# A change to a kernel

A Trainium2 kernel in raw Bass. Each change is traced through the code before it is run; then its result is given, and at the end why.

## The inputs

From the reference program:

~~~python
D_MODEL = 1024
BATCH = 1
SEQ = 256
DEPTH = 2
N_MEM = 256
D_FF = 2816
EPS = 1e-6
GLA_HEADS = 4
GLA_DK = D_MODEL // 2 // GLA_HEADS
GLA_DV = D_MODEL // GLA_HEADS
GLA_GATE_RANK = 16
GLA_GATE_TAU = 16.0
GLA_CHUNK = 64
MLA_HEADS = 8
MLA_Q_RANK = 384
MLA_KV_RANK = 256
MLA_NOPE = 128
MLA_ROPE = 64
MLA_DV = 128
ROPE_BASE = 10000.0
Q_BLOCK = 128
MEM_HEADS = 4
MEM_DH = 128
MEM_Q_WIDTH = MEM_HEADS * MEM_DH
MIX_WIDTH = D_MODEL + MEM_Q_WIDTH
GLA_WIDTHS = (GLA_HEADS * GLA_DK, GLA_HEADS * GLA_DK, GLA_HEADS * GLA_DV,
              GLA_GATE_RANK, GLA_HEADS * GLA_DV, MEM_Q_WIDTH)
GLA_IN = sum(GLA_WIDTHS)
GLA_SPLITS = tuple(int(c) for c in np.cumsum(GLA_WIDTHS)[:-1])
MLA_WIDTHS = (MLA_Q_RANK, MLA_KV_RANK, MLA_ROPE, MEM_Q_WIDTH)
MLA_IN = sum(MLA_WIDTHS)
MLA_SPLITS = tuple(int(c) for c in np.cumsum(MLA_WIDTHS)[:-1])
N_GLA = (DEPTH + 1) // 2
N_MLA = DEPTH // 2
HEAD_DIM = 64
N_TOK_HEADS = 12
N_KV_HEADS = 3
GQA_GROUP = N_TOK_HEADS // N_KV_HEADS
def setup_inputs(seed=0):
    out = dict(first_inputs(seed))
    for name, value in second_inputs(seed + 1).items():
        if name != "x":
            out[name + "_2"] = value
    return out
def setup_inputs(seed=0):
    import zlib
    import numpy as np
    out = dict(_drawn_inputs(seed))
    spreads = {}
    factors = {'ffn1_norm': 2.892,
     'ffn2_norm': 3.92,
     'mem_norm': 8.0,
     'memq_norm': 8.0,
     'memk_norm': 8.0,
     'gla_out_norm': 4.428,
     'mla_q_norm': 8.0,
     'mla_kv_norm': 7.179,
     'mla_qn_norm': 8.0,
     'mla_qr_norm': 8.0,
     'mla_kn_norm': 8.0,
     'mla_kr_norm': 8.0,
     'mem_norm_g_2': 6.487,
     'g_mix_post_2': 20.883,
     'attn_sink_2': 64.0,
     'qk_norm_g_2': 38.906,
     'g_ffn_pre_2': 10.334,
     'g_ffn_post_2': 22.27}
    for name, (base, spread) in spreads.items():
        noise = np.random.default_rng([zlib.crc32(name.encode()), seed]).standard_normal(out[name].shape)
        drawn = base * np.exp(spread * noise) if base else spread * noise
        out[name] = __import__('jax').numpy.asarray(drawn.astype(out[name].dtype))
    for name, factor in factors.items():
        out[name] = (out[name] * factor).astype(out[name].dtype)
    return out
~~~

## The kernel

This version passes the check below. Parts that the changes do not touch are left out, as marked.

~~~python
from contextlib import ExitStack
import numpy as np
import concourse.bass as bass
from concourse import mybir
ALU = mybir.AluOpType
ACT = mybir.ActivationFunctionType
F32 = mybir.dt.float32
F32R = mybir.dt.float32r
BF16 = mybir.dt.bfloat16
U32 = mybir.dt.uint32
AX_X = mybir.AxisListType.X
P = 128
S = 256
TT = S // P
D = 1024
KD = D // P
# ... lines 17 to 19 left out
EPS = 1e-6
NB = 4
# ... lines 22 to 28 stand in the diff
HSLOT = [4, 5, 6, 7, 12, 13, 14, 15, 8, 9, 10, 11]
def in_units(tiles):
    return [tiles[a:a + PER] for a in range(0, len(tiles), PER)]
PLAN = {"half": in_units([(d, c) for d in range(KD) for c in range(CH)]),
        "add": in_units([(d, k) for d in range(4) for k in range(8)]
                        + [(d, k) for d in range(4) for k in range(8, MIX)]
                        + [(d, k) for d in range(4, KD) for k in range(MIX)])}
LANDS = {end: [max(j for j, unit in enumerate(plan) if d in [t[0] for t in unit]) for d in range(KD)]
# ... lines 37 to 42 left out
GH, GDK, GDV, GC, GTAU, GRANK = 4, 128, 256, 64, 16.0, 16
MH, NOPE, ROPE, MDV, QR, KVR = 8, 128, 64, 128, 384, 256
XH, XD = 4, 128
CW = QR + KVR + ROPE
CQ = 512
QH, KH, HD = 12, 3, 64
# ... lines 49 to 53 left out
ORDER_MLA = [8, 9, 10, 11] + list(range(8))
# ... lines 55 to 57 left out
WIDE, CROSSED = ((0, 1), (2, 3)), ((4, 5), (0, 1))
NARROW, LOWER, MIDDLE, UPPER = ((4,), (5,)), ((0,), (1,)), ((2,), (3,)), ((6,), (7,))
TURNED = {"fpost0": (4, 5, 6, 7), "post1": (6, 7, 0, 1), "fpost1": (6, 7, 0, 1)}
BANKS = 4
MEM_SLOT = 8
MEMORY = range(MEM_SLOT, MEM_SLOT + KD)
MASKED = -1e30
HALF = [slice(0, 512), slice(512, D)]
def rotation(pos, dims, theta):
    inv = (1.0 / theta ** (np.arange(0, dims, 2, dtype=np.float32) / np.float32(dims))).astype(np.float32)
# ... lines 68 to 89 left out
    at, n = {}, 0
    for name, a in parts.items():
        at[name] = (n, n + a.shape[1])
        n += a.shape[1]
    return at, np.concatenate([np.asarray(a, np.float32) for a in parts.values()], 1)
# ... lines 95 to 104 left out
ROW_AT = {"qr": 0, "kr": 64, "qk": 128, "sink": 256}
# ... lines 106 to 125 left out
    at, col, index = {}, 0, {"act": 0, "dve": 0, "fold": 0}
    for n, (name, who, cols, mean) in enumerate(s):
        index[who] += 1
        at[name] = (n + 1, index[who], who, col, cols, mean)
        col += cols
    return at, col
STAT, STAT_W = statistics()
SQUARED = {name: TT * (n + 1) for n, name in enumerate(("memq0", "memq1", "memk1", "kn", "qn", "qr", "bq"))}
QUERY_SCALE = {"memq0": (XH, XD ** -0.5), "memq1": (XH, XD ** -0.5), "qn": (MH, (NOPE + ROPE) ** -0.5),
               "bq": (QH, HD ** -0.5)}
# ... lines 136 to 158 left out
    def rows(self, m, per=1):
# ... lines 160 to 246 left out
def build(nc, units, x_in, mem_in, mem2_in, const_in, gain_in, row_in, alpha_in, out):
    NU = units.shape[0]
    with ExitStack() as ctx:
# ... lines 250 to 253 left out
        ps = ctx.enter_context(nc.psum_tensor("ps", [P, 8, 512], F32))
# ... lines 255 to 259 left out
        rows = sb("rows", [P, TT, D])
        junk = sb("junk", [P, QR])
        acts = sb("acts", [P, 16, 2, S], F32R)
        act_hi, act_lo = acts[:, :, 0, :], acts[:, :, 1, :]
# ... lines 264 to 267 left out
        prob = sb("prob", [P, NB, TT, S])
        probT = rows[:, 0, :].rearrange("p (k t s) -> p k t s", k=2, t=TT)
        kmT = sb("kmT", [P, 4, S])
        vm = sb("vm", [P, TT, 512])
# ... lines 272 to 287 left out
        minus_sink = sb("minus_sink", [P, QH])
# ... lines 289 to 292 left out
        top = sb("top", [P, NB, TT])
        total = sb("total", [P, NB, TT])
        inv = sb("inv", [P, NB, TT])
        es = sb("es", [P, NB, TT])
# ... lines 297 to 299 left out
        ident = constant("ident")
# ... lines 301 to 320 left out
        scale_ready = sem("scale_ready")
# ... lines 322 to 341 left out
        turned = sem("turned")
        turn_hi = sem("turn_hi")
        turn_taken = sem("turn_taken")
        evac_act = sem("evac_act")
        evac_dve = sem("evac_dve")
# ... lines 347 to 357 left out
        score_done = sem("score_done")
        top_ready = sem("top_ready")
        exp_done = sem("exp_done")
        prob_ready = sem("prob_ready")
        probT_done = sem("probT_done")
        probT_ready = sem("probT_ready")
        head_done = sem("head_done")
        head_hi = sem("head_hi")
        head_lo = sem("head_lo")
# ... lines 367 to 401 left out
        m_k, m_v, m_qn = (arena3(at, TT, 1024) for at in (M_K, M_V, M_QN))
        m_qr = arena3(M_QR, TT, MH * ROPE)
# ... lines 404 to 409 left out
        square_q = vm
# ... lines 411 to 433 left out
        def memory_jobs(i):
            return [dict(q=[qmT[:, h, t * P:(t + 1) * P] for t in range(TT)], k=kmT[:, h, :], more=None,
                         v=[vm[:, t, h * XD:(h + 1) * XD] for t in range(TT)],
                         rows=(0, XD), kt=(ORDER_GLA, ORDER_MLA)[i].index(8 + h), causal=False, mask=None, sink=None,
                         rms=(f"memq{i}", h))
                    for h in range(XH)]
        def mla_jobs():
            jobs = []
            for h in range(MH):
                jobs.append(dict(q=[m_k[:, t, h * P:(h + 1) * P] for t in range(TT)], k=m_kT[:, h, :],
                                 more=([m_qrT[:, h // 2, t * P:(t + 1) * P] for t in range(TT)], m_krTs[h % 2]),
                                 v=[m_v[:, t, h * MDV:(h + 1) * MDV] for t in range(TT)], rows=(0, MDV),
                                 kt=ORDER_MLA.index(h),
                                 causal=True, mask=constant("causal"), sink=None, rms=("qn", h)))
            return jobs
# ... lines 449 to 477 left out
        def keys_of(job, t):
            return (t + 1) * P if job["causal"] else S
        def scores_of(job, j, t):
            at = S * (1 - t if job["causal"] else t)
            return ps[:, j % NB, at:at + keys_of(job, t)]
        def queries_of(job, k):
            return slice(k * P, S) if job["causal"] else slice(0, S)
        def query_scale(job):
            name, h = job["rms"]
            return stat(name, means).rearrange("p (t h) -> p t h", t=TT)[:, :, h]
        def head_out(j, a, m):
            return ps[a:a + m, 6 + j % 2, 0:S]
# ... lines 490 to 493 left out
        def turn_tiles(src, n, width=P):
# ... lines 495 to 668 left out
        def _(act):
            class Stages:
# ... lines 671 to 673 left out
                def step(self, ins):
                    ins.then_inc(act_step, 1)
                    self.steps += 1
                    act.wait_ge(act_step, self.steps)
# ... lines 678 to 680 left out
                def split(self, n):
                    for _ in range(n):
                        u = self.u
                        if u >= NU:
                            return
                        act.wait_ge(raw_landed[u % RAW], 16 * (u // RAW + 1))
                        if u >= RING:
                            act.wait_ge(unit_used, u - RING + 1)
                        nc.scalar.activation(whi[:, u % RING, :], raw[:, u % RAW, :], ACT.Copy).then_inc(hi_ready, 1)
                        self.u += 1
# ... lines 691 to 712 left out
                def high(self, src, at, k):
                    nc.scalar.activation(act_hi[:, k, :], src, ACT.Copy, scale=gain[:, at:at + 1]).then_inc(norm_hi, 1)
# ... lines 715 to 721 left out
                def bank_squares(self, src, here, beside={}):
# ... lines 723 to 725 left out
                    for b in range(BANKS):
                        here(b)
                        nc.scalar.activation(sq[:, b], src(b), ACT.Square).then_inc(square_ready, 1)
# ... lines 729 to 741 left out
                def take(self, dsts):
                    for pair in pairs(dsts):
                        self.g += 1
                        act.wait_ge(turned, self.g)
                        for n, (d, col) in enumerate(pair):
                            src = ps[:, 6 + (self.g - 1) % 2, n * S:(n + 1) * S].rearrange("p (t s) -> p t s", t=TT)
                            scale = 1.0 if col is None else gain[:, col:col + 1]
                            ins = nc.scalar.activation(d, src, ACT.Copy, scale=scale)
                        ins.then_inc(turn_taken, 1)
                def take_key_halves(self):
# ... lines 752 to 754 left out
                    for e, dst in enumerate(m_krTs):
                        own = slice(ROPE * e, ROPE * (e + 1))
                        ins = nc.scalar.activation(dst[own, :], ps[own, 6 + (self.g - 1) % 2, 0:S], ACT.Copy)
                    ins.then_inc(turn_taken, 1)
                def evacuate(self, units_, dst, banks, name):
                    self.projected(units_)
                    act.wait_ge(rstd_ready, STAT[name][0])
# ... lines 762 to 770 stand in the diff
                def norm_beside_keys(self, name, g, k0, m):
                    self.prepared = False
                    self.split(4)
                    self.evacuate(4, km, NARROW, f"mem{m}")
# ... lines 775 to 785 left out
                def ffn(self, name, g, k, end, m=None, low=None):
# ... lines 787 to 796 left out
                    def chunk(c):
# ... lines 798 to 806 left out
                        nc.scalar.activation(hids[:, c, 0, :], hid[:, c % 2, :], ACT.Copy).then_inc(hid_hi_ready, 1)
# ... lines 808 to 890 left out
                def gla(self):
# ... lines 892 to 900 left out
                    nc.scalar.activation(at_arena(G_Q, 1024), ps[:, 0:2, :].rearrange("p a b -> p (a b)"), ACT.Copy,
                                         scale=GDK ** -0.5).then_inc(q_out, 1)
# ... lines 903 to 906 left out
                    for dst, src, sc in ((G_QI, G_A, 1), (G_KJ, G_A, -1), (G_QX, G_B, 1), (G_KD, G_C, 1)):
                        nc.scalar.activation(at_arena(dst, 1024), at_arena(src, 1024), ACT.Exp,
                                             scale=sc / GTAU).then_inc(gla_act, 1)
# ... lines 910 to 917 left out
                    act.wait_ge(evac_dve, self.ea)
                    act.wait_ge(evac_act, self.ea)
                    nc.scalar.activation(at_arena(G_R, 2048), at_arena(G_R, 2048), ACT.Silu).then_inc(gla_act, 1)
                    self.split(2)
                    for t in range(TT):
                        act.wait_ge(gla_pe, 6 + t)
                        for h in range(GH):
                            n = STAT[f"gla{t}"][3] + h
# ... lines 926 to 937 stand in the diff
                    self.squares_of(square_q, qm)
                    self.split(2)
                    self.take([(by_tile(qmT[:, h, :]), GAIN_AT["memq_norm"] + 1) for h in range(XH)])
# ... lines 941 to 948 left out
                    act.wait_ge(evac_dve, self.ea)
                    act.wait_ge(evac_act, self.ea)
# ... lines 951 to 961 left out
                    self.squares_of(rows, m_k)
                    self.split(3)
                    self.evacuate(3, m_qn, CROSSED, "cq")
                    self.split(1)
                    act.wait_ge(ss_dve, STAT["kn"][1])
                    self.squares_of(rows, m_qn)
# ... lines 968 to 978 stand in the diff
                    at = GAIN_AT["mla_qn_norm"]
                    self.take([(m_k[:, :, h * P:(h + 1) * P], at) for h in range(MH)])
                    self.split(1)
                    self.g += 2
# ... lines 983 to 989 stand in the diff
                    if b == 1:
                        self.take([(kmT[:, 2 + k, :], None) for k in range(2)])
                    self.evacuate(8, b_p[:, :, 0:QKW], WIDE, rms)
                    if b == 1:
                        self.squares_of(rows, b_p[:, :, 0:QKW])
# ... lines 995 to 1009 left out
                def pair_attention(self, jobs, values):
                    n, base = len(jobs) // 2, self.pairs
                    for s in range(n + 4):
                        if s == 2:
                            values()
                        if 3 <= s < n + 3:
                            p = s - 3
                            act.wait_ge(pair_turned, base + p + 1)
                            if p >= 1:
                                act.wait_ge(pair_out, base + p)
# ... lines 1020 to 1022 left out
                        if 1 <= s <= n:
                            p = s - 1
                            act.wait_ge(pair_top, base + p + 1)
                            if p >= 2:
                                act.wait_ge(pair_turned, base + p - 1)
                            for e in range(2):
# ... lines 1029 to 1031 left out
                                for t in range(TT):
                                    scale = HD ** -0.5 if job["rms"] is None else query_scale(job)[:, t:t + 1]
                                    ins = nc.scalar.activation(prob[:, j, t, :], ps[:, j, t * S:(t + 1) * S], ACT.Exp,
                                                               scale=scale, bias=top[:, j, t:t + 1],
                                                               accum_out=total[:, j, t:t + 1])
                            ins.then_inc(pair_exp, 1)
                        if s >= n + 4 - AHEAD:
# ... lines 1039 to 1083 stand in the diff
        def _(dve):
            V = nc.vector
            class Stages:
                u = used = g = th = ea = xs = ends = gu = jobs = steps = his = cols = spreads = sums_ = turns = squares = 0
                halves = 0
                prepared = False
                def step(self, ins):
                    ins.then_inc(dve_step, 1)
                    self.steps += 1
                    dve.wait_ge(dve_step, self.steps)
# ... lines 1094 to 1096 left out
                def split(self, n):
                    for _ in range(n):
                        u = self.u
                        if u >= NU:
                            return
                        dve.wait_ge(hi_ready, u + 1)
                        V.tensor_tensor(wlo[:, u % RING, :], raw[:, u % RAW, :], whi[:, u % RING, :].bitcast(F32),
                                        ALU.subtract).then_inc(lo_ready, 1)
                        self.u += 1
                def take_lo(self, gains, dst):
                    for pair in pairs(list(enumerate(gains))):
# ... lines 1108 to 1110 left out
                        for n, (k, col) in enumerate(pair):
                            src = ps[:, 6 + (self.g - 1) % 2, n * S:(n + 1) * S]
# ... lines 1113 to 1117 left out
                def take(self, dsts):
                    for pair in pairs(dsts):
                        self.g += 1
                        dve.wait_ge(turned, self.g)
                        for n, (d, col) in enumerate(pair):
                            src = ps[:, 6 + (self.g - 1) % 2, n * S:(n + 1) * S]
# ... lines 1124 to 1168 left out
                def evacuate(self, units_, dst, banks, name):
                    self.projected(units_)
                    dve.wait_ge(rstd_ready, STAT[name][0])
                    V.tensor_scalar(dst[:, 1, :], filled(banks[1], dst.shape[-1]), stat(name)[:, 1:2], None, ALU.mult
                                    ).then_inc(evac_dve, 1)
                    self.ea += 1
# ... lines 1175 to 1337 left out
                def gla(self):
                    dve.wait_ge(params_landed, 48)
                    V.tensor_scalar(minus_sink[:], row[:, ROW_AT["sink"]:ROW_AT["sink"] + QH], -1.0, None, ALU.mult)
# ... lines 1341 to 1390 left out
                    for e in range(2):
                        r = slice(e * GC, (e + 1) * GC)
                        mask = constant("tril")[r].bitcast(U32).unsqueeze(1).to_broadcast([GC, 8, GC])
# ... lines 1394 to 1422 left out
                    for t in range(TT):
# ... lines 1424 to 1428 left out
                                                         scalar=rstd[:, col + h:col + h + 1],
                                                         in1=g_r[:, t, w], op0=ALU.mult, op1=ALU.mult)
# ... lines 1431 to 1442 stand in the diff
                    a, b, c, d = (y.rearrange("p (t h c) -> p t h c", t=TT, h=heads) for y in tmp(n))
                    tabs = [y.unsqueeze(2).to_broadcast([P, TT, heads, half]) for y in tables]
# ... lines 1445 to 1452 left out
                def mla(self):
# ... lines 1454 to 1470 left out
                    dve.wait_ge(evac_act, self.ea)
                    dve.wait_ge(evac_dve, self.ea)
# ... lines 1473 to 1496 left out
                    self.evacuate(3, m_qn, CROSSED, "cq")
                    self.split(1)
                    kn = m_k.rearrange("p t (h w) -> p t h w", h=MH)
                    self.scale_heads("kn", kn, kn, MH, NOPE).then_inc(rows_ready, 1)
# ... lines 1501 to 1510 stand in the diff
                    self.evacuate(2, m_v, CROSSED, "ckv")
                    self.split(2)
# ... lines 1513 to 1515 left out
                    V.tensor_tensor(v[:, :, :, 0, :], a, b_, ALU.subtract)
                    self.step(V.tensor_tensor(v[:, :, :, 1, :], c, d, ALU.add))
                    dve.wait_ge(ratio_ready, 2)
                    qr = m_qr.rearrange("p t (h w) -> p t h w", h=MH)
# ... lines 1520 to 1528 stand in the diff
                    if b == 1:
                        self.tables(b_tab, "cos_b", "sin_b", (ROW_AT["qk"], ROW_AT["qk"] + HD))
                        self.split(4)
                        self.mean(rms, 5)
# ... lines 1533 to 1539 left out
                    dve.wait_ge(evac_dve, self.ea)
                    dve.wait_ge(evac_act, self.ea)
# ... lines 1542 to 1585 left out
                def pair_attention(self, jobs, values):
                    n, base = len(jobs) // 2, self.pairs
                    for s in range(n + 4):
                        if s == 2:
                            values()
                        if 2 <= s < n + 2:
                            p, job = s - 2, jobs[2 * s - 4]
                            dve.wait_ge(pair_exp, base + p + 1)
                            if job["sink"] is not None:
                                self.step(V.tensor_tensor(of_pair(total, p), of_pair(total, p), of_pair(es, p), ALU.add))
                            if p >= 2:
                                dve.wait_ge(pair_prob, base + p - 1)
# ... lines 1598 to 1601 left out
                        if s < n:
                            p, job = s, jobs[2 * s]
                            dve.wait_ge(pair_scored, base + p + 1)
                            self.step(V.tensor_reduce(of_pair(top, p), pair_scores(p), AX_X, ALU.max))
                            if job["rms"] is not None:
                                name, h = job["rms"]
                                dve.wait_ge(scale_ready, list(QUERY_SCALE).index(name) + 1)
                                scale = stat(name, means).rearrange("p (t h) -> p h t", t=TT)[:, h:h + 2, :]
# ... lines 1610 to 1620 left out
                        if s >= 4:
                            p, kt = s - 4, jobs[2 * s - 8]["kt"]
                            dve.wait_ge(pair_out, base + p + 1)
                            o = ps[:, 6 + p % 2, 0:S]
                            V.tensor_copy(act_hi[:, kt, :], o).then_inc(pair_hi, 1)
                            dve.wait_ge(pair_hi, base + p + 1)
                            V.tensor_tensor(act_lo[:, kt, :], o, act_hi[:, kt, :].bitcast(F32), ALU.subtract
# ... lines 1628 to 1682 stand in the diff
        def _(pe):
            T = nc.tensor
            class Stages:
                u = g = ea = xs = gu = jobs = row_sets = diags = spreads = folds = his = outs = 0
# ... lines 1687 to 1697 left out
                def evacuated(self):
                    if self.ea:
                        pe.wait_ge(evac_act, self.ea)
                        pe.wait_ge(evac_dve, self.ea)
# ... lines 1702 to 1714 left out
                def all_taken(self):
                    pe.wait_ge(turn_taken, self.g)
# ... lines 1717 to 1725 left out
                def spread(self, bank):
# ... lines 1727 to 1729 left out
                    T.matmul(ps[:, bank, 0:S], ones[:], diag, start=True, stop=True).then_inc(spread_done, 1)
# ... lines 1731 to 1733 left out
                def project(self, kts, width, banks, per=1, between={}, taken=True, fresh=False):
                    if taken:
                        self.all_taken()
                    for k in range(len(kts)):
                        if k in between:
                            between[k]()
                        if fresh:
                            self.his += 1
                            pe.wait_ge(norm_hi, self.his)
                        self.row_tile(kts, k, width, banks, per, fresh)
                    self.ea += 1
                    for t in range(TT):
                        for b in banks[t]:
                            self.owner[b] = ((evac_act, evac_dve)[t], self.ea)
# ... lines 1748 to 1994 left out
                def out_tile(self, k):
                    if self.order is ORDER_GQA:
                        self.sum_rows(*self.head(k), k == 0, k == len(self.order) - 1)
                    else:
                        self.tiles_unit("add", k, self.mixed)
# ... lines 2000 to 2014 left out
                def gla(self):
# ... lines 2016 to 2076 left out
                    beside = {2 * n + 1: lambda n=n: added(n) for n in range(3)}
                    self.project(range(KD), 1024, WIDE, between=beside, taken=False)
                    def read():
# ... lines 2080 to 2082 left out
                        for t in range(TT):
                            for h in range(GH):
# ... lines 2085 to 2087 left out
                                for m, (q, n) in enumerate(states):
                                    ins = T.matmul(ps_y[:, t, w], q, g_state[:, h, n, :], start=False,
                                                   stop=m == len(states) - 1)
                            ins.then_inc(gla_pe, 1)
                    pe.wait_ge(gla_dve, 11)
                    def first_scores():
# ... lines 2094 to 2107 stand in the diff
                    queries = self.ea
                    pe.wait_ge(mean_cols, STAT["mix1"][1])
                    def memory_queries():
                        pe.wait_ge(evac_act, queries)
                        pe.wait_ge(evac_dve, queries)
# ... lines 2113 to 2115 left out
                    def latents(k):
                        pe.wait_ge(evac_act, self.latents_at + k)
                        pe.wait_ge(evac_dve, self.latents_at + k)
# ... lines 2119 to 2140 left out
                    def first_scores():
# ... lines 2142 to 2144 left out
                    self.project(MEMORY, 512, NARROW, 2, taken=False,
                                 between={1: keys, 4: position_free_queries, 5: first_scores, 7: rotated_queries})
                    self.order = ORDER_MLA
                    self.attention(memory_jobs(1) + mla_jobs(), XH)
                def gqa(self, b):
                    jobs = gqa_jobs(b)
                    def memory_queries():
                        pe.wait_ge(evac_act, queries)
                        pe.wait_ge(evac_dve, queries)
# ... lines 2154 to 2204 left out
                def pair_attention(self, jobs):
# ... lines 2206 to 2208 left out
                    for s in range(2, n + 3):
                        if s < n:
                            pe.wait_ge(pair_exp, base + s - 1)
# ... lines 2212 to 2214 left out
                        if s == n:
                            pe.wait_ge(pair_exp, base + n - 1)
                            head = self.head(0)
                            self.sum_rows(*head, True, False, (0,))
                        if s < n + 2:
                            p = s - 2
                            pe.wait_ge(pair_prob, base + p + 1)
                            if p >= 1:
                                pe.wait_ge(pair_copied, base + p)
# ... lines 2224 to 2229 left out
                        if s >= 3:
                            p = s - 3
                            pe.wait_ge(pair_copied, base + p + 1)
                            if p >= 2:
                                pe.wait_ge(pair_lo, base + p - 1)
# ... lines 2235 to 2240 left out
                        if s == n:
                            pe.wait_ge(pair_exp, base + n)
# ... lines 2243 to 2247 left out
                def scores_of_jobs(self, jobs, some):
                    for j in some:
                        job = jobs[j]
                        for t in range(TT):
                            n_keys = keys_of(job, t)
                            scores = scores_of(job, j, t)
                            ins = T.matmul(scores, job["q"][t], job["k"][:, 0:n_keys], start=True,
                                           stop=job["more"] is None)
                            if job["more"] is not None:
# ... lines 2257 to 2303 stand in the diff
def kernel(**inputs):
    import concourse.bacc as _bacc
# ... lines 2306 to 2314 left out
    rows = np.concatenate([w["mla_qr_norm"].ravel(), w["mla_kr_norm"].ravel(), w["qk_norm_g_2"][0][:, AXIAL].ravel(),
                           w["attn_sink_2"].ravel()])[None]
# ... lines 2317 to 2330 left out
~~~

## The check

Each version is built for the chip and then run in the instruction-level simulator with its race detector on. The run must end, and the outputs must be finite and agree with the reference within bounds. A version can fail by a data race, a semaphore race, a deadlock, NaN or inf, wrong values, a read of memory that it has not written, or a refusal by the build. The simulator fills memory that was never written with NaN and refuses most reads of bytes that still belong to an earlier tile. The race detector takes semaphore waits and drains, with what follows from them, as order. Queue order serves between TensorE's matmuls and transposes, except in the row-tile case below; on another engine it does not order a compute instruction's write after an earlier compute instruction's read, whatever the distance. It also counts as data races, when nothing orders them, two engines on one PSUM bank and 32-partition quadrant, reads included; two matmuls from different row tiles of one tiling mode into one bank and quadrant; and two Pool instructions in which different Q7 cores both read or both write the same 16 partitions, the cores being counted from each operand's start partition. A wait on an engine's compute instruction covers its earlier compute instructions. Most reads of SBUF or PSUM bytes last written under another tensor's name are refused, padding included.

## Change 1, to the kernel above

~~~diff
--- before.py
+++ after.py
@@ -22,7 +22,7 @@
 RAW, RING, LEAD = 6, 6, 4
 DRAIN = 3
 IDLE = 14
-BESIDE = {1: (0, 4), 2: (4, 6), 3: (6, 8)}
+SCORES_AHEAD = 1
 ARENA_AT = 184192
 PER = UNIT // P
 MIX = 12
@@ -762,9 +762,9 @@
                     nc.scalar.activation(dst[:, 0, :], filled(banks[0], dst.shape[-1]), ACT.Copy,
                                          scale=stat(name)[:, 0:1]).then_inc(evac_act, 1)
                     self.ea += 1
-                def squares_of(self, dst, src):
-                    act.wait_ge(evac_dve, self.ea)
-                    act.wait_ge(evac_act, self.ea)
+                def squares_of(self, dst, src, at=None):
+                    act.wait_ge(evac_dve, at or self.ea)
+                    act.wait_ge(evac_act, at or self.ea)
                     for t in range(TT):
                         nc.scalar.activation(dst[:, t, 0:src.shape[-1]], src[:, t, :], ACT.Square
                                              ).then_inc(squared, 1)
@@ -926,12 +926,28 @@
                             self.square(ps_y[:, t, h * GDV:(h + 1) * GDV], sums[:, n:n + 1], h == GH - 1)
                     self.split(1)
                     at = GAIN_AT["gla_out_norm"]
-                    def beside(s):
-                        if s == 2:
-                            self.evacuate(4, vm, NARROW, "mem0")
-                        a, b = BESIDE[s]
+                    jobs = memory_jobs(0)
+                    def gated(a, b):
                         self.take_hi([at + k % 2 for k in range(a, b)], HSLOT[a])
-                    self.attention(memory_jobs(0), {s: lambda s=s: beside(s) for s in BESIDE})
+                    gated(0, 4)
+                    self.exps(jobs, 0)
+                    self.exps(jobs, 1)
+                    self.evacuate(4, vm, NARROW, "mem0")
+                    gated(4, 8)
+                    self.copied(jobs, 0)
+                    self.copied(jobs, 1)
+                    self.exps(jobs, 2)
+                    self.exps(jobs, 3)
+                    self.split(1)
+                    self.head_high(jobs, 0)
+                    self.head_high(jobs, 1)
+                    self.split(1)
+                    self.copied(jobs, 2)
+                    self.copied(jobs, 3)
+                    self.split(1)
+                    self.head_high(jobs, 2)
+                    self.head_high(jobs, 3)
+                    self.jobs += XH
                 def mla(self):
                     self.split(4)
                     self.evacuate(4, qm, NARROW, "mix1")
@@ -968,11 +984,12 @@
                     self.take([(kmT[:, h, :], GAIN_AT["memk_norm"] + 1) for h in range(XH)])
                     self.split(1)
                     self.evacuate(2, m_qr, MIDDLE, "cq")
-                    self.split(1)
+                    self.split(2)
+                    after_queries = self.ea
+                    self.evacuate(2, m_v, CROSSED, "ckv")
                     act.wait_ge(ss_dve, STAT["memk1"][1])
-                    self.squares_of(square_q, m_qr)
-                    self.split(2)
-                    self.evacuate(2, m_v, CROSSED, "ckv")
+                    self.squares_of(square_q, m_qr, after_queries)
+                    self.split(1)
                     self.take_key_halves()
                     self.take([(by_tile(m_kT[:, h, :]), GAIN_AT["mla_kn_norm"]) for h in range(MH)])
                     self.split(2)
@@ -983,7 +1000,7 @@
                     def values():
                         self.evacuate(4, vm, NARROW, "mem1")
                         self.split(1)
-                    self.attention(memory_jobs(1) + mla_jobs(), {2: values})
+                    self.attention(memory_jobs(1) + mla_jobs(), {4: values})
                 def gqa(self, b):
                     rms = f"pre{b}"
                     self.split(8)
@@ -1039,45 +1056,45 @@
                             self.split(1)
                     self.pairs += n
                 pairs = 0
+                def exps(self, jobs, j):
+                    job = jobs[j]
+                    act.wait_ge(top_ready, self.jobs + j + 1)
+                    for t in range(TT):
+                        n_keys = keys_of(job, t)
+                        scale = HD ** -0.5 if job["rms"] is None else query_scale(job)[:, t:t + 1]
+                        ins = nc.scalar.activation(prob[:, j % NB, t, 0:n_keys], scores_of(job, j, t), ACT.Exp,
+                                                   scale=scale, bias=top[:, j % NB, t:t + 1],
+                                                   accum_out=total[:, j % NB, t:t + 1])
+                    ins.then_inc(exp_done, 1)
+                def copied(self, jobs, j):
+                    act.wait_ge(probT_done, self.jobs + j + 1)
+                    if jobs[j]["causal"]:
+                        for k in range(TT):
+                            q = queries_of(jobs[j], k)
+                            ins = nc.scalar.activation(probT[:, j % 2, k, q],
+                                                       ps[:, 4 + j % 2, k * S + q.start:k * S + q.stop], ACT.Copy)
+                    else:
+                        ins = nc.scalar.activation(probT[:, j % 2, :, :].rearrange("p k q -> p (k q)"),
+                                                   ps[:, 4 + j % 2, :], ACT.Copy)
+                    ins.then_inc(probT_ready, 1)
+                def head_high(self, jobs, j):
+                    a, m = jobs[j]["rows"]
+                    act.wait_ge(head_done, self.jobs + j + 1)
+                    nc.scalar.activation(act_hi[a:a + m, HSLOT[jobs[j]["kt"]], :], head_out(j, a, m), ACT.Copy
+                                         ).then_inc(head_hi, 1)
                 def attention(self, jobs, beside={}):
-                    n, base = len(jobs), self.jobs
+                    n = len(jobs)
                     for s in range(n + 5):
                         if 1 <= s <= n:
-                            j, job = s - 1, jobs[s - 1]
-                            act.wait_ge(top_ready, base + j + 1)
-                            for t in range(TT):
-                                n_keys = keys_of(job, t)
-                                if job["sink"] is not None and t == 0:
-                                    nc.scalar.activation(es[:, j % NB, :], top[:, j % NB, :], ACT.Exp, bias=job["sink"])
-                                src = scores_of(job, j, t)
-                                scale = HD ** -0.5 if job["rms"] is None else query_scale(job)[:, t:t + 1]
-                                ins = nc.scalar.activation(prob[:, j % NB, t, 0:n_keys], src, ACT.Exp, scale=scale,
-                                                           bias=top[:, j % NB, t:t + 1],
-                                                           accum_out=total[:, j % NB, t:t + 1])
-                            ins.then_inc(exp_done, 1)
+                            self.exps(jobs, s - 1)
                         if s in beside:
                             beside[s]()
                         if 4 <= s < n + 4:
-                            j = s - 4
-                            act.wait_ge(probT_done, base + j + 1)
-                            if jobs[j]["causal"]:
-                                for k in range(TT):
-                                    q = queries_of(jobs[j], k)
-                                    ins = nc.scalar.activation(probT[:, j % 2, k, q],
-                                                               ps[:, 4 + j % 2, k * S + q.start:k * S + q.stop],
-                                                               ACT.Copy)
-                            else:
-                                ins = nc.scalar.activation(probT[:, j % 2, :, :].rearrange("p k q -> p (k q)"),
-                                                           ps[:, 4 + j % 2, :], ACT.Copy)
-                            ins.then_inc(probT_ready, 1)
+                            self.copied(jobs, s - 4)
                         if s >= n + 5 - AHEAD:
                             self.split(1)
                         if s >= 5:
-                            j, job = s - 5, jobs[s - 5]
-                            a, m = job["rows"]
-                            act.wait_ge(head_done, base + j + 1)
-                            nc.scalar.activation(act_hi[a:a + m, HSLOT[job["kt"]], :], head_out(j, a, m),
-                                                 ACT.Copy).then_inc(head_hi, 1)
+                            self.head_high(jobs, s - 5)
                     self.jobs += n
             model(Stages())
         @block.vector
@@ -1431,12 +1448,27 @@
                         ins.then_inc(rows_ready, 1)
                     self.split(1)
                     at = GAIN_AT["gla_out_norm"]
-                    def beside(s):
-                        a, b = BESIDE[s]
+                    jobs = memory_jobs(0)
+                    def gated(a, b):
                         self.take_lo([at + k % 2 for k in range(a, b)], HSLOT[a])
-                        if s == 1:
-                            self.evacuate(4, vm, NARROW, "mem0")
-                    self.attention(memory_jobs(0), {s: lambda s=s: beside(s) for s in BESIDE})
+                    self.tops(jobs, 0)
+                    self.tops(jobs, 1)
+                    gated(0, 4)
+                    self.scaled(jobs, 0)
+                    self.scaled(jobs, 1)
+                    self.evacuate(4, vm, NARROW, "mem0")
+                    gated(4, 8)
+                    self.tops(jobs, 2)
+                    self.tops(jobs, 3)
+                    self.scaled(jobs, 2)
+                    self.scaled(jobs, 3)
+                    self.split(1)
+                    self.head_low(jobs, 0)
+                    self.head_low(jobs, 1)
+                    self.split(2)
+                    self.head_low(jobs, 2)
+                    self.head_low(jobs, 3)
+                    self.jobs += XH
                 def rotate(self, v, tables, tmp, before_write=None):
                     heads, half = v.shape[2], v.shape[4]
                     n = TT * heads * half
@@ -1501,10 +1533,9 @@
                     self.g += 2
                     self.split(1)
                     self.evacuate(2, m_qr, MIDDLE, "cq")
-                    self.split(1)
+                    self.split(2)
                     dve.wait_ge(squared, SQUARED["qn"])
                     self.sums_of("qn", rows, MH)
-                    self.split(1)
                     dve.wait_ge(squared, SQUARED["qr"])
                     self.sums_of("qr", square_q, MH)
                     self.split(2)
@@ -1520,9 +1551,8 @@
                     self.scale_heads("qr", qr, qr, MH, ROPE).then_inc(rows_ready, 1)
                     def values():
                         self.take([(m_qrT[:, h, :], None) for h in range(MH // 2)])
-                        self.split(1)
                         self.evacuate(4, vm, NARROW, "mem1")
-                        self.split(1)
+                        self.split(2)
                     self.attention(memory_jobs(1) + mla_jobs(), {3: values})
                 def gqa(self, b):
                     rms = f"pre{b}"
@@ -1628,55 +1658,48 @@
                                             ).then_inc(pair_lo, 1)
                     self.pairs += n
                 pairs = 0
+                def tops(self, jobs, j):
+                    job = jobs[j]
+                    dve.wait_ge(score_done, self.jobs + j + 1)
+                    if job["mask"] is not None:
+                        middle = ps[:, j % NB, P:3 * P]
+                        self.step(V.tensor_tensor(middle, middle, job["mask"], ALU.add))
+                    if job["causal"]:
+                        for t in range(TT):
+                            ins = V.tensor_reduce(inv[:, j % NB, t:t + 1], scores_of(job, j, t), AX_X, ALU.max)
+                    else:
+                        ins = V.tensor_reduce(inv[:, j % NB, :],
+                                              ps[:, j % NB, :].rearrange("p (t k) -> p t k", t=TT), AX_X, ALU.max)
+                    self.step(ins)
+                    dve.wait_ge(scale_ready, list(QUERY_SCALE).index(job["rms"][0]) + 1)
+                    V.scalar_tensor_tensor(out=top[:, j % NB, :], in0=inv[:, j % NB, :], scalar=-1.0,
+                                           in1=query_scale(job), op0=ALU.mult, op1=ALU.mult).then_inc(top_ready, 1)
+                def scaled(self, jobs, j):
+                    dve.wait_ge(exp_done, self.jobs + j + 1)
+                    self.step(V.reciprocal(inv[:, j % NB, :], total[:, j % NB, :]))
+                    for t in range(TT):
+                        p_ = prob[:, j % NB, t, 0:keys_of(jobs[j], t)]
+                        ins = V.tensor_scalar(p_, p_, inv[:, j % NB, t:t + 1], None, ALU.mult)
+                    ins.then_inc(prob_ready, 1)
+                def head_low(self, jobs, j):
+                    a, m = jobs[j]["rows"]
+                    slot = HSLOT[jobs[j]["kt"]]
+                    dve.wait_ge(head_hi, self.jobs + j + 1)
+                    V.tensor_tensor(act_lo[a:a + m, slot, :], head_out(j, a, m), act_hi[a:a + m, slot, :].bitcast(F32),
+                                    ALU.subtract).then_inc(head_lo, 1)
                 def attention(self, jobs, beside={}):
-                    n, base = len(jobs), self.jobs
+                    n = len(jobs)
                     for s in range(n + 5):
                         if s < n:
-                            j, job = s, jobs[s]
-                            dve.wait_ge(score_done, base + j + 1)
-                            if job["mask"] is not None:
-                                middle = ps[:, j % NB, P:3 * P]
-                                self.step(V.tensor_tensor(middle, middle, job["mask"], ALU.add))
-                            if job["causal"]:
-                                for t in range(TT):
-                                    ins = V.tensor_reduce(inv[:, j % NB, t:t + 1], scores_of(job, j, t), AX_X, ALU.max)
-                            else:
-                                ins = V.tensor_reduce(inv[:, j % NB, :],
-                                                      ps[:, j % NB, :].rearrange("p (t k) -> p t k", t=TT), AX_X, ALU.max)
-                            self.step(ins)
-                            if job["rms"] is not None:
-                                dve.wait_ge(scale_ready, list(QUERY_SCALE).index(job["rms"][0]) + 1)
-                                V.scalar_tensor_tensor(out=top[:, j % NB, :], in0=inv[:, j % NB, :], scalar=-1.0,
-                                                       in1=query_scale(job), op0=ALU.mult, op1=ALU.mult
-                                                       ).then_inc(top_ready, 1)
-                            elif job["sink"] is None:
-                                V.tensor_scalar(top[:, j % NB, :], inv[:, j % NB, :], -HD ** -0.5, None,
-                                                ALU.mult).then_inc(top_ready, 1)
-                            else:
-                                V.tensor_scalar(top[:, j % NB, :], inv[:, j % NB, :], -HD ** -0.5, job["minus_sink"],
-                                                ALU.mult, ALU.min).then_inc(top_ready, 1)
+                            self.tops(jobs, s)
+                        if 2 <= s < n + 2:
+                            self.scaled(jobs, s - 2)
                         if s in beside:
                             beside[s]()
-                        if 2 <= s < n + 2:
-                            j, job = s - 2, jobs[s - 2]
-                            dve.wait_ge(exp_done, base + j + 1)
-                            if job["sink"] is not None:
-                                self.step(V.tensor_tensor(total[:, j % NB, :], total[:, j % NB, :], es[:, j % NB, :],
-                                                          ALU.add))
-                            self.step(V.reciprocal(inv[:, j % NB, :], total[:, j % NB, :]))
-                            for t in range(TT):
-                                p_ = prob[:, j % NB, t, 0:keys_of(job, t)]
-                                ins = V.tensor_scalar(p_, p_, inv[:, j % NB, t:t + 1], None, ALU.mult)
-                            ins.then_inc(prob_ready, 1)
                         if s >= n + 5 - AHEAD:
                             self.split(1)
                         if s >= 5:
-                            j, job = s - 5, jobs[s - 5]
-                            a, m = job["rows"]
-                            dve.wait_ge(head_hi, base + j + 1)
-                            V.tensor_tensor(act_lo[a:a + m, HSLOT[job["kt"]], :], head_out(j, a, m),
-                                            act_hi[a:a + m, HSLOT[job["kt"]], :].bitcast(F32),
-                                            ALU.subtract).then_inc(head_lo, 1)
+                            self.head_low(jobs, s - 5)
                     self.jobs += n
             model(Stages())
         @block.tensor
@@ -2094,14 +2117,33 @@
                         self.all_taken()
                         pe.wait_ge(rows_ready, self.row_sets + 1)
                         self.scores_of_jobs(memory_jobs(0), range(2))
-                    def gated_rows(s):
-                        if s == 1:
+                    def gated_rows(a, b):
+                        if a == 0:
                             self.ready_rows(2)
-                        a, b = BESIDE[s]
                         self.turn(turn_tiles(rows, KD)[a:b])
-                    self.project(MEMORY, 512, NARROW, 2, between={2: read, 5: first_scores, 7: lambda: gated_rows(1)})
+                    jobs, base = memory_jobs(0), self.jobs
+                    self.project(MEMORY, 512, NARROW, 2, between={2: read, 5: first_scores, 6: lambda: gated_rows(0, 4)})
                     self.order = ORDER_GLA
-                    self.attention(memory_jobs(0), 2, {s: lambda s=s: gated_rows(s) for s in (2, 3)})
+                    self.jobs_done(jobs)
+                    gated_rows(4, 8)
+                    self.scores_of_jobs(jobs, (2, 3))
+                    self.evacuated()
+                    self.turned_job(jobs, 0)
+                    self.turned_job(jobs, 1)
+                    self.all_taken()
+                    pe.wait_ge(exp_done, base + 1)
+                    self.out_tile(0)
+                    self.output_of_job(jobs, 0)
+                    self.output_of_job(jobs, 1)
+                    pe.wait_ge(exp_done, base + 2)
+                    self.out_tile(1)
+                    self.turned_job(jobs, 2)
+                    self.turned_job(jobs, 3)
+                    pe.wait_ge(exp_done, base + XH)
+                    self.out_tile(2)
+                    self.output_of_job(jobs, 2)
+                    self.output_of_job(jobs, 3)
+                    self.jobs += XH
                 def mla(self):
                     self.project(range(KD), 512, NARROW, 2, fresh=True,
                                  between={3: lambda: self.columns_of_fold(1, 6), 5: lambda: self.columns_of_fold(0, 7)})
@@ -2257,47 +2299,48 @@
                                 ins = T.matmul(scores, job["more"][0][t], job["more"][1][:, 0:n_keys],
                                                start=False, stop=True)
                         ins.then_inc(score_done, 1)
-                def attention(self, jobs, issued, beside={}):
+                def turned_job(self, jobs, j):
+                    pe.wait_ge(prob_ready, self.jobs + j + 1)
+                    if j >= 2:
+                        pe.wait_ge(probT_ready, self.jobs + j - 1)
+                    for k in range(TT):
+                        for t in range(k if jobs[j]["causal"] else 0, TT):
+                            ins = T.transpose(ps[:, 4 + j % 2, k * S + t * P:k * S + (t + 1) * P],
+                                              prob[:, j % NB, t, k * P:(k + 1) * P], ident)
+                    ins.then_inc(probT_done, 1)
+                def output_of_job(self, jobs, j):
+                    job = jobs[j]
+                    pe.wait_ge(probT_ready, self.jobs + j + 1)
+                    if j >= 2:
+                        pe.wait_ge(head_lo, self.jobs + j - 1)
+                    a, m = job["rows"]
+                    for k in range(TT):
+                        q = queries_of(job, k)
+                        ins = T.matmul(head_out(j, a, m)[:, q], job["v"][k], probT[:, j % 2, k, q],
+                                       start=k == 0, stop=k == TT - 1)
+                    ins.then_inc(head_done, 1)
+                def jobs_done(self, jobs):
+                    self.done = {job["kt"]: (head_lo, self.jobs + j + 1) for j, job in enumerate(jobs)}
+                def attention(self, jobs, issued):
                     n, base = len(jobs), self.jobs
-                    self.done = {job["kt"]: (head_lo, base + j + 1) for j, job in enumerate(jobs)}
+                    self.jobs_done(jobs)
                     for s in range(2, n + 4):
-                        if s == NB and not beside:
-                            self.all_taken()
-                        if issued <= s < n:
-                            if s >= NB:
-                                pe.wait_ge(exp_done, base + s + 1 - NB)
-                            self.scores_of_jobs(jobs, [s])
-                        if s in beside:
-                            beside[s]()
+                        j = s + SCORES_AHEAD
+                        if issued <= j < n:
+                            if j == NB:
+                                self.all_taken()
+                            pe.wait_ge(exp_done, base + j + 1 - NB)
+                            self.scores_of_jobs(jobs, [j])
                         if s == 3:
                             self.evacuated()
-                        if beside and s == NB:
-                            self.all_taken()
                         if n < s <= n + DRAIN:
                             if s == n + 1:
                                 pe.wait_ge(exp_done, base + n)
                             self.out_tile(s - n - 1)
                         if 3 <= s < n + 3:
-                            j = s - 3
-                            pe.wait_ge(prob_ready, base + j + 1)
-                            if j >= 2:
-                                pe.wait_ge(probT_ready, base + j - 1)
-                            for k in range(TT):
-                                for t in range(k if jobs[j]["causal"] else 0, TT):
-                                    ins = T.transpose(ps[:, 4 + j % 2, k * S + t * P:k * S + (t + 1) * P],
-                                                      prob[:, j % NB, t, k * P:(k + 1) * P], ident)
-                            ins.then_inc(probT_done, 1)
+                            self.turned_job(jobs, s - 3)
                         if s >= 4:
-                            j, job = s - 4, jobs[s - 4]
-                            pe.wait_ge(probT_ready, base + j + 1)
-                            if j >= 2:
-                                pe.wait_ge(head_lo, base + j - 1)
-                            a, m = job["rows"]
-                            for k in range(TT):
-                                q = queries_of(job, k)
-                                ins = T.matmul(head_out(j, a, m)[:, q], job["v"][k], probT[:, j % 2, k, q],
-                                               start=k == 0, stop=k == TT - 1)
-                            ins.then_inc(head_done, 1)
+                            self.output_of_job(jobs, s - 4)
                     self.jobs += n
             model(Stages())
 XS = 10
~~~

### Trace

1. Inventory, in diff order.
- Constants: `BESIDE` goes, `SCORES_AHEAD = 1` comes.
- ACT `squares_of`: optional `at` replaces `self.ea` in the two evacuation waits.
- ACT `gla`: the `attention` call becomes a written sequence over probT (in `rows`), banks 0-7, act slots 4-15.
- ACT `mla`: the `m_v` evacuation (banks 4, 5) moves before the `m_qr` squares; splits 1+2 become 2+1; `values` moves from trip 2 to 4.
- ACT `attention`: bodies become `exps`, `copied`, `head_high`; sink branch gone.
- DVE `gla`: written sequence; `mla`: splits regrouped; `values`: split 1+1 becomes 2 after the evacuation.
- DVE `attention`: `tops`, `scaled`, `head_low`; `beside` now follows `scaled`.
- PE `gla`: gated turns at k=6, then a written sequence with `out_tile` behind `exp_done` +1, +2, +4.
- PE `attention`: scores are issued one trip earlier.

2. GLA, gated rows. PE turns rows 0-3 at k=6 after `ready_rows(2)`, and 4-7 after the projection. `HSLOT[0]` is 4, giving slots 4-7; `HSLOT[4]` is 12, giving 12-15. Does the second write hit `MEMORY` slots 8-15 while they are projected? ACT and DVE both run `evacuate(4, vm, ...)` before `gated(4, 8)`, and PE issues those turns after k=7; `turned` then covers the projection matmuls. Ordered.

3. probT is `rows[:, 0, :]`, 2x2x256 = 1024 columns, the source of the gated turns. `copied(jobs, 0)` waits `probT_done` base+1. PE issues `gated_rows(4, 8)` before `turned_job(jobs, 0)`, so that wait covers the turns. `copied(2)` overwrites probT slot 0, read by `output_of_job(0)`; PE issues that output before `turned_job(2)`, whose increment is waited on. Slot 1 is alike.

4. GLA PSUM. Scores 0, 1 go to banks 0, 1 as before. Scores 2, 3 go to banks 2, 3 after `ready_rows(2)`. Banks 4, 5 hold the vm projection; `self.evacuated()` stands before `turned_job(0)`. `turned_job(2)` waits `probT_ready` base+1 before reusing bank 4. Banks 6, 7: `all_taken()` precedes the outputs, and outputs 2, 3 wait `head_lo` base+1, base+2. `out_tile(0)` waits only `exp_done` base+1: is its bank 0? The bank map of `tiles_unit` is left out. The first plan units are d=0, 1, 2 with k<8. With d//2 they touch banks 0, 0, 1; with one bank per d, banks 0, 1, 2. The waits 1, 2, 4 cover both layouts. The gated slots they read are covered by `all_taken()`.

5. GLA deadlock walk. DVE: tops 0, 1 need scores issued at k=5. ACT `gated(0, 4)` needs the k=6 turns, and DVE's lo part follows ACT's. ACT exps 0, 1 need tops 0, 1. DVE scaled 0, 1 need those exps. Both evacuate once k=7 is done. `gated(4, 8)` uses PE turns that wait at most on the first takes. ACT copied 0, 1 need prob_ready 1, 2, already given. PE `all_taken` needs DVE `gated(4, 8)`, which comes before tops 2, 3. Outputs 0, 1 need copied 0, 1. ACT exps 2, 3 need tops 2, 3. DVE head_low 0, 1 precede its `split(2)`, so PE output 2 gets `head_lo`. No cycle.

6. Splits. `split(8)` then `evacuate(8, ...)` in `gqa` suggests that evacuation does not split. With a lead of four and memory units ending at M, ACT's three GLA splits are M+4, M+5, M+6, needing `unit_used` M-1, M, M+1. The last needs only `out_tile(0)`, and PE issues it before job 0's output. Even with a lead one larger, `out_tile(1)` stands before `turned_job(2)`, hence before the split after `copied(3)`. DVE's 1+2 equals ACT's three, and its `split(2)` waits on nothing PE gets from later head_lows.

7. MLA, `m_v` moved. `after_queries` is saved before the evacuation, so `squares_of` waits for both m_qr halves and not for DVE's m_v half, which comes later on DVE; without that a cycle would exist. New order: ACT m_v evacuation, then squares qr; DVE waits `SQUARED["qr"]`. Does PE's m_v projection need a split behind that DVE wait? Counting back from the attention's end at lead four, ACT holds through Q+4 and DVE through Q+3 at the m_qr evacuation, with Q, Q+1 for m_qr and Q+2, Q+3 for m_v. Both are split already. The PE lines around this projection and the arena offset of M_V are left out; the printed lines show no wait on the qr sums there and no other user of those bytes.

8. square_q is vm. The `ss_dve` wait for memk1 still stands directly before the squares. The bytes of `vm` go to `values` only after the first exps, which follow `top_ready`, a DVE increment issued after `sums_of("qr", square_q, MH)`.

9. MLA attention, scores one trip early. Trip s=3 issues job 4 into bank 0 before `turned_job(0)`. The removed protection: score_done 5 used to imply PE's transposes of job 0 and thus prob_ready 1.
- Bank 0: the `exp_done` base+1 wait covers ACT's read, and DVE's through `top_ready`.
- prob slot 0: could ACT `exps(4)` overwrite what the transposes read? ACT reaches it at s=5, after `copied(0)` at s=4 waited `probT_done` base+1. At the last, exps(11) runs at s=12, behind copied(7) at s=11. Closed.
- inv slot 0: tops(4) writes what scaled(0) reads. DVE runs scaled(0) at s=2, and tops(3) at s=3 has a `self.step` wait, covering it. For a middle trip, tops(8) follows the step of tops(7), itself after scaled(4).
- total slot 0: the same step precedes `top_ready` 5, ahead of ACT's accumulate.
- top slot 0: tops(4) follows score_done 5, which follows exp_done 1.

10. MLA waits. PE s=3 `all_taken` needs DVE `values` at s=3, after tops(3) and scaled(1); these need score_done 4 (issued with XH) and exp_done 2, both free of PE's s=3. DVE's `split(2)` there may need ACT's split at s=4; ACT reaches it after exps(3), needing tops(3), already done. PE `evacuated()` waits on ACT s=4 `values`, which stands before `copied(0)`. Closed. Later, PE s=10 issues job 11 behind exp_done base+8, whose scores went out at s=6.

11. Removed sink branches: both remaining job lists have `sink=None` and an `rms`, and the pair path keeps its own. `self.jobs += XH` stands on all three engines. Operands and engines are unchanged.

12. Weighing: no fault follows from the printed lines. The riskiest new access is `exps(4)` writing prob slot 0 after the early scores; ACT's earlier wait on `probT_done` in `copied(0)` closes it. Remaining doubt lies in the unseen PE order and arena layout around ACT's earlier m_v evacuation. A pass is forecast.

Verdict before the run: it passes the check (chance of passing: 80 in 100).

### Result

The version passed the check. It also gave the right result on a Trainium2 chip.

## Why change 1 passed

A near version failed with a data race:

~~~text
RaceCondition: Single-core race (core 0)
WRITE(arena_49) without proper synchronization with prior op READ(arena_49) which is PE instruction #4536, but this WRITE is only synchronized with PE instructions through #4524.
Prior Instruction I-11241 :  PE Matmult out=[dt.float32@ps_set+256:[[4096, 128], [1, 128]]] in=[dt.float32@arena_49_set+10240:[[11264, 128], [1, 128]], dt.float32@arena_49_set+9216:[[11264, 128], [1, 128]]] start_tensor_calc=False stop_tensor_calc=True tile_size=(128, 128) tile_position=(0, 0) 
Current Instruction I-5310 : DVE TensorCopy wait:S[turned]>=27 out=[dt.float32@arena_49_set+9216:[[11264, 128], [1, 256]]] in=[dt.float32@ps_set+3072:[[4096, 128], [1, 256]]] 
~~~

From that version to this one:

~~~diff
--- before.py
+++ after.py
@@ -1662,4 +1662,7 @@
                     job = jobs[j]
                     dve.wait_ge(score_done, self.jobs + j + 1)
+                    if job["mask"] is not None:
+                        middle = ps[:, j % NB, P:3 * P]
+                        self.step(V.tensor_tensor(middle, middle, job["mask"], ALU.add))
                     if job["causal"]:
                         for t in range(TT):
@@ -2325,9 +2328,10 @@
                         j = s + SCORES_AHEAD
                         if issued <= j < n:
+                            if j == NB:
+                                self.all_taken()
                             pe.wait_ge(exp_done, base + j + 1 - NB)
                             self.scores_of_jobs(jobs, [j])
                         if s == 3:
                             self.evacuated()
-                            self.all_taken()
                         if n < s <= n + DRAIN:
                             if s == n + 1:
~~~

The change issues scores one trip early, so MLA job 4 (j = 4 at s = 3) goes out then. It is the first job with `more`: its second matmul reads `m_qrT[:, 0, 0:128]`, which DVE's `values` fills at s = 3 with `self.take([(m_qrT[:, h, :], None) ...])`. What orders that read after the copies is `if j == NB: self.all_taken()`, a wait on `turn_taken` placed before `scores_of_jobs`. The rule, from the code and the check, is that the wait must precede the consumer.

The near version had `self.all_taken()` under `if s == 3:`, after those scores. Its message fits the two sides. PE #4536 writes `ps_set+256` (bank 0, 128 columns: causal t = 0) with `start_tensor_calc=False`, the `more` matmul, and reads `arena_49` at 9216 and 10240. The DVE TensorCopy, behind `turned` >= 27, takes `ps_set+3072` (bank 6) into 256 columns at 9216. These are likely `m_qrT[:, 0, :]` and, four blocks of 256 later, `m_krTs[0]`. DVE is ordered only through PE #4524, before the matmul, so it could write while or after PE read.

The near version also lacked the `job["mask"]` addition in `tops`. That does not touch this race; without it causal scores would go unmasked, and that effect alone was not run.

The trace in hindsight. The forecast was right. Steps 9 and 10 decided it, but the reasons miss the likeliest break. Step 9 checks bank, `prob`, `inv`, `total` and `top` for the early job 4, not its operand `m_qrT`. Step 10 meets `all_taken` only as a deadlock question ("PE s=3 `all_taken` needs DVE `values` at s=3") and never says that it must stand before the scores. Step 12 names `prob` slot 0 instead. Steps 4, 6 and 7 rested on left-out lines or a guess: the bank map of `tiles_unit`, the unit counts, and PE order with the arena layout. The passing run settles their doubts in the simulator; the separate chip result was right too.

To carry over. When a software pipeline issues a matmul a trip earlier, list its operands as well as its PSUM bank and buffers, and check that the wait on whoever writes each operand still stands before the matmul, not just in the same trip.
